# A change to a kernel

A Trainium2 kernel in raw Bass. Each change is traced through the code before it is run; then its result is given, and at the end why.

## The inputs

From the reference program:

~~~python
D_MODEL = 2048
BATCH = 1
SEQ = 256
DEPTH = 1
N_META = 16
BLOCK_Q = 128
ROPE_THETA = 500000.0
EPS = 1e-6
N_DIFF_HEADS = 8
DIFF_HEAD_DIM = 64
DIFF_V_DIM = 2 * DIFF_HEAD_DIM
DIFF_ROT_DIM = DIFF_HEAD_DIM // 4
N_FOX_HEADS = 8
FOX_HEAD_DIM = 128
N_BRANCH = 2
DIFF_QK_W = N_DIFF_HEADS * 2 * DIFF_HEAD_DIM
DIFF_V_W = N_DIFF_HEADS * DIFF_V_DIM
FOX_W = N_FOX_HEADS * FOX_HEAD_DIM
W_IN_SPLITS = (DIFF_QK_W, DIFF_QK_W, DIFF_V_W, FOX_W, FOX_W, FOX_W, N_FOX_HEADS, D_MODEL, D_MODEL)
W_IN_COLS = sum(W_IN_SPLITS)
PEER_HEADS = 8
PEER_N_KEYS = 128
PEER_N_EXPERTS = PEER_N_KEYS * PEER_N_KEYS
PEER_KEY_DIM = 128
PEER_HALF = PEER_KEY_DIM // 2
PEER_TOPK = 16
PEER_CHUNK = 128
kernel_name = 'hybrid_diff_fox_peer_meta'
_drawn_inputs = setup_inputs
def setup_inputs(seed: int = 0) -> dict:
    key = jax.random.key(seed)
    ks = jax.random.split(key, 24)
    f32 = jnp.float32
    nrm = lambda k, shape, sc: jax.random.normal(k, shape, f32) * sc
    L_ = DEPTH
    return {
        'x': nrm(ks[0], (BATCH, SEQ, D_MODEL), 1.0),
        'meta_tokens': nrm(ks[1], (N_META, D_MODEL), 1.0),
        'norm_mix_g': 1.0 + nrm(ks[2], (L_, D_MODEL), 0.02),
        'w_in': nrm(ks[3], (L_, D_MODEL, W_IN_COLS), D_MODEL ** -0.5),
        'b_forget': 2.0 + nrm(ks[4], (L_, N_FOX_HEADS), 0.5),
        'b_gate': nrm(ks[5], (L_, N_BRANCH, D_MODEL), 0.02),
        'diff_q_norm_g': 1.0 + nrm(ks[6], (L_, DIFF_HEAD_DIM), 0.02),
        'diff_k_norm_g': 1.0 + nrm(ks[7], (L_, DIFF_HEAD_DIM), 0.02),
        'fox_q_norm_g': 1.0 + nrm(ks[8], (L_, FOX_HEAD_DIM), 0.02),
        'fox_k_norm_g': 1.0 + nrm(ks[9], (L_, FOX_HEAD_DIM), 0.02),
        'lambda_q1': nrm(ks[10], (L_, DIFF_HEAD_DIM), 0.1),
        'lambda_k1': nrm(ks[11], (L_, DIFF_HEAD_DIM), 0.1),
        'lambda_q2': nrm(ks[12], (L_, DIFF_HEAD_DIM), 0.1),
        'lambda_k2': nrm(ks[13], (L_, DIFF_HEAD_DIM), 0.1),
        'diff_subln_g': 1.0 + nrm(ks[14], (L_, DIFF_V_DIM), 0.02),
        'w_branch_diff': nrm(ks[15], (L_, DIFF_V_W, D_MODEL), DIFF_V_W ** -0.5),
        'w_branch_fox': nrm(ks[16], (L_, FOX_W, D_MODEL), FOX_W ** -0.5),
        'w_out': nrm(ks[17], (L_, D_MODEL, D_MODEL), D_MODEL ** -0.5),
        'norm_peer_g': 1.0 + nrm(ks[18], (L_, D_MODEL), 0.02),
        'peer_w_query': nrm(ks[19], (L_, D_MODEL, PEER_HEADS * PEER_KEY_DIM), D_MODEL ** -0.5),
        'peer_sub_keys': nrm(ks[20], (L_, PEER_HEADS, 2, PEER_N_KEYS, PEER_HALF), PEER_HALF ** -0.5),
        'peer_expert_u': nrm(ks[21], (L_, PEER_N_EXPERTS, D_MODEL), D_MODEL ** -0.5),
        'peer_expert_v': nrm(ks[22], (L_, PEER_N_EXPERTS, D_MODEL), PEER_HEADS ** -0.5),
    }
def setup_inputs(seed=0):
    import zlib
    import numpy as np
    out = dict(_drawn_inputs(seed))
    spreads = {}
    factors = {'b_gate': 5.61,
     'diff_q_norm_g': 3.004,
     'diff_k_norm_g': 3.153,
     'fox_q_norm_g': 17.527,
     'fox_k_norm_g': 18.597,
     'lambda_q1': 6.328,
     'diff_subln_g': 9.302,
     'norm_peer_g': 11.389}
    for name, (base, spread) in spreads.items():
        noise = np.random.default_rng([zlib.crc32(name.encode()), seed]).standard_normal(out[name].shape)
        drawn = base * np.exp(spread * noise) if base else spread * noise
        out[name] = __import__('jax').numpy.asarray(drawn.astype(out[name].dtype))
    for name, factor in factors.items():
        out[name] = (out[name] * factor).astype(out[name].dtype)
    return out
~~~

## The kernel

This version passes the check below. Parts that the changes do not touch are left out, as marked.

~~~python
import numpy as np
from contextlib import ExitStack
import concourse.bass as bass
from concourse import mybir
F32 = mybir.dt.float32
F32R = mybir.dt.float32r
U32 = mybir.dt.uint32
BF16 = mybir.dt.bfloat16
ACT = mybir.ActivationFunctionType
ALU = mybir.AluOpType
AX = mybir.AxisListType
ds = bass.ds
P = 128
D = 2048
KC = D // P
META = 16
T = 256
L = META + T
HEADS = 8
PER_HEAD = 10
NK = 128
TOPK = 16
# ... lines 23 to 29 left out
LAM_INIT = 0.2
HALF = 1024
# ... lines 32 to 35 left out
F_BRANCH = B_W_IN
F_OUT = F_BRANCH + B_BRANCH
F_QUERY = F_OUT + B_OUT
F_U = F_QUERY + B_QUERY
F_V = F_U + B_U
BLOCKS = F_V + B_V
PIECES = [(0, 2), (2, 4), (4, 8), (8, 12), (12, 16)]
STARTS = {a: n for n, (a, b) in enumerate(PIECES)}
QK_AT = {"dq": (0, T), "dk": (T, L), "fq": (T + L, T), "fk": (2 * T + L, L)}
QK_W = 2 * (T + L)
PAIRS = (0, 2, 6, 7, 8, 9)
# ... lines 47 to 52 stand in the diff
FIRST_CONSTS = P + 1
PARAMS = [("g_mix", KC), ("g_peer", KC), ("b_gate", 2 * KC), ("g_dq", 1), ("g_dk", 1), ("g_fq", 1), ("g_fk", 1),
          ("g_sub", 1), ("b_forget", 1), ("lambdas", 256), ("w_forget", KC * HEADS), ("sub_keys", HEADS * NK)]
def columns(table):
    at, out = 0, {}
# ... lines 58 to 62 left out
    at, width = columns(CONSTS)
# ... lines 64 to 92 left out
def spread(ap, dim, n):
    shape = list(ap.shape)
    shape[dim] = n
    return ap.broadcast_to(shape)
class Chain:
    def __init__(self, eng, sem):
        self.eng, self.sem, self.base, self.n = eng, sem, 0, 0
    def link(self, ins, before_max=False):
        self.n += 1
        ins.then_inc(self.sem, 1)
        self.eng.wait_ge(self.sem, self.base + self.n)
        if before_max:
            self.stand(self.n)
# ... lines 106 to 113 stand in the diff
        self.base, self.n = self.start + turns * self.per_turn, 0
def hybrid_layer(nc, stream, u_cols, u_rows, v_rows, x_t, params, consts, h1_rows, gates_at, cum_at, out):
    with ExitStack() as ctx:
        def sb(name, cols, dt=F32):
            return ctx.enter_context(nc.sbuf_tensor(name, [P, cols], dt))
        def sem(name):
            return ctx.enter_context(nc.semaphore(name))
# ... lines 121 to 123 left out
        whi = sb("whi", 4 * HALF, F32R)
        wlo = sb("wlo", 2 * HALF, F32R)
        small = sb("small", 1472)
        psum = ctx.enter_context(nc.psum_tensor("psum", [P, 8 * 512], F32))
        def bank(b, a=0, w=512):
            return psum[:, b * 512 + a:b * 512 + a + w]
# ... lines 130 to 132 left out
            def take(self, w):
                a = self.a
                self.a += w
                assert self.a <= self.b, (self.a, self.b)
                return arena[:, a:a + w]
            def again(self):
                return Region(self.first, self.b)
# ... lines 140 to 147 left out
        xT = low.take(KC * L).rearrange("p (k t) -> p k t", k=KC)
        r_gates = low.sub(2 * KC * T)
        p_sb = low.take(p_w)
        scal = low.take(16)
# ... lines 152 to 155 left out
        c_sb = high.take(c_w)
        C = {n: c_sb[:, a:a + w] for n, (a, w) in c_at.items()}
        C.update({n: p_sb[:, a:a + w] for n, (a, w) in p_at.items()})
        wf = C["w_forget"].rearrange("p (k h) -> p k h", k=KC)
        neg_lam = scal[:, 0:1]
# ... lines 161 to 172 stand in the diff
        qk_std = w1.take(QK_W)
        qk = w1.take(QK_W)
        assert w1.a <= r_work.a + KC * L
        w1.a = w0.a
# ... lines 177 to 180 left out
        vT = [w1.take(L), small[:, T:T + L]]
# ... lines 182 to 205 left out
        best, index, gate_exp = (late.take(TOPK) for n in range(3))
# ... lines 207 to 238 left out
        xhi, xlo = (xr[:, n * KC * L:(n + 1) * KC * L].rearrange("p (k t) -> p k t", k=KC) for n in range(2))
# ... lines 240 to 284 left out
        def f(ap):
            return ap.bitcast(F32)
# ... lines 287 to 289 left out
        bank_free = sem("bank_free")
        low_copied, low_added = sem("x_lo_half_copied"), sem("x_lo_half_added")
        loaded, x_loaded = sem("constants_loaded"), [sem(f"x_loaded{n}") for n in range(4)]
# ... lines 293 to 298 stand in the diff
        forget_abs, cum_done, cum_stored, cum_moved, lam_dots, lam_exp = (
            sem("forget_abs"), sem("cum_done"), sem("cum_stored"), sem("cum_moved"), sem("lambda_dots"),
            sem("lambda_exp"))
# ... lines 302 to 306 left out
        pt_done, pt_ready, pv_done, o_ready = sem("p_transposed"), sem("p_ready"), sem("pv_done"), sem("heads_out")
        sig_done, key_scores, scores_sb = sem("sigmoids"), sem("head_key_scores"), sem("head_scores_in_sbuf")
# ... lines 309 to 311 left out
        padding_set = sem("padding_set")
# ... lines 313 to 332 left out
        def hi_half(act, base, k):
            s = k % 4
            act.wait_ge(landed[s], base * 4 + 16 * (k // 4 + 1))
            nc.scalar.activation(whi[:, s * HALF:(s + 1) * HALF], raw[:, s * HALF:(s + 1) * HALF],
                                 ACT.Copy).then_inc(hi_done, 1)
        def lo_half(dve, base, k):
            s = k % 4
            dve.wait_ge(hi_done, base + k + 1)
            nc.vector.tensor_tensor(wlo[:, k % 2 * HALF:(k % 2 + 1) * HALF], raw[:, s * HALF:(s + 1) * HALF],
                                    f(whi[:, s * HALF:(s + 1) * HALF]), ALU.subtract).then_inc(lo_done, 1)
# ... lines 343 to 349 left out
        def lo_block(dve, b):
# ... lines 351 to 354 left out
            if split:
                for z in range(2):
                    if z:
                        dve.wait_ge(hi_done, 2 * F_U + 2 * b + 2)
                    nc.vector.tensor_tensor(lows[b % 2][:, z], *(t[:, z] for t in halves), ALU.subtract).then_inc(lo_done, 1)
            else:
# ... lines 361 to 379 stand in the diff
                    sp.wait_ge(lo_done, i * 4 + (s + 1))
                    load(i * 4 + (4 + s), s)
            def load_block(b):
                sp.dma_start(slots[b % 3], u_blocks[b] if b < B_U else v_blocks[b - B_U]).then_inc(block_landed[b % 3], 16)
# ... lines 384 to 386 left out
            def move_picks(h):
                sp.wait_ge(picked[1], h + 1)
                if h > 1:
                    sp.wait_ge(moved[h % 2], 64 * (h // 2))
# ... lines 391 to 429 left out
        def _(pe):
# ... lines 431 to 459 left out
            def pair_block(base, k, b_free, b, both, hi, split=None):
                pe.wait_ge(bank_free, b_free)
                first, second = {}, {}
                if split is not None:
                    first, second = ({a - c: split + n + 1 for n, (a, _) in enumerate(PIECES) if c <= a < c + 8}
                                     for c in (0, 8))
                pair_half(base, k, b, both[0:8], hi[0:8], True, False, first)
                pair_half(base, k + 1, b, both[8:16], hi[8:16], False, True, second)
            def mul_block(base, k, b_free, acc, hi, lo, split=None):
                pe.wait_ge(bank_free, b_free)
                first, second = {}, {}
                if split is not None:
                    first, second = ({a - c: split + n + 1 for n, (a, b) in enumerate(PIECES) if c <= a < c + 8}
# ... lines 473 to 514 stand in the diff
                        pe.wait_ge(roped, i + 1)
                        for n, keys in enumerate(KEYS):
                            for c, b in enumerate((3, 6)):
# ... lines 518 to 547 left out
                    if p in (8, 9):
                        j = p - 8
                        pe.wait_ge(pt_ready, i * 2 + j + 1)
                        pe.wait_ge(o_ready, i * 2 + j + 1)
                        pe.wait_ge(v_ready, i * 2 + j + 1)
                        if j:
                            mm(bank(7, 0, T), C["mean128"], o_sq, start=True, stop=True).then_inc(o_ms, 1)
                        mm(bank(2, j * T, T), v[j][:, 0:P], pT[j][:, 0:T], start=True, stop=False)
                        mm(bank(2, j * T + P - META, META + P), v[j][:, P:2 * P], pT[j][:, T:T + META + P],
# ... lines 557 to 562 stand in the diff
                base = i * 4 + 2 * F_BRANCH
                pair_half(base, 2 * q, 2 + q % 2, both[0:8], hi[0:8], True, True, split[0])
                pair_half(base, 2 * q + 1, q % 2, both[8:16], hi[8:16], True, True, split[1])
# ... lines 566 to 682 left out
            def last_value_block(c):
# ... lines 684 to 692 left out
                for n in range(4):
                    last = mm(psum[0:TS, (4 + n) * 512:(5 + n) * 512], Whi[q][:, P:TD], lo_w[n], start=False, stop=True,
                              skip_group_check=True)
                    if n % 2:
                        last.then_inc(low_products, 1)
                for n in range(4):
# ... lines 699 to 701 left out
                    mm(bank(n), Whi[q][:, 0:P], lo_w[n], start=False, stop=True,
                       skip_group_check=True).then_inc(last_products, 1)
            last_value_block(B_V - 1)
        @block.scalar
        def _(act):
# ... lines 707 to 741 stand in the diff
                        hi_half(act, i * 20, 2 * p + 4)
                        A(sm[:, 18:19], C["eps"], ACT.Sqrt)
                    act.wait_ge(half_done, i * 20 + 2 * p + 2)
# ... lines 745 to 773 stand in the diff
                            last = A(rope_a[a:a + 32, :], qk[b:b + 32, 0:T + L], ACT.Copy)
                        last.then_inc(rot_done, 1)
                    if p in (2, 4):
                        q, k = (("dq", "dk"), ("fq", "fk"))[p // 2 - 1]
# ... lines 778 to 781 left out
                        A(qk_std[:, at:at + n], bank(3 if p == 2 else 4, 0, L), ACT.Sqrt,
                          bias=eps).then_inc(head_std, 1)
                    if p in (5, 6):
# ... lines 785 to 788 left out
                        for c in ((0, 1), (2,))[j]:
                            act.wait_ge(masked, i * 3 + c + 1)
                            for n, keys in enumerate(KEYS):
                                s = prob[c][:, n * KEYS[0]:n * KEYS[0] + keys]
                                last = A(s, s, ACT.Exp, scale=-1.0, bias=neg_max[:, 2 * c + n:2 * c + n + 1],
                                         accum_out=zsum[:, 2 * c + n:2 * c + n + 1])
                            last.then_inc(exped, 1)
                    if p in (8, 9):
                        j = p - 8
                        act.wait_ge(pv_done, i * 2 + j + 1)
                        if j == 0:
# ... lines 800 to 805 stand in the diff
                    act.wait_ge(heads_normed, HEADS)
# ... lines 807 to 815 stand in the diff
                A(br[j], bank(2 * (1 - j) + q, T, T), ACT.Copy).then_inc(low_copied, 1)
            def branch_hi(i, m):
# ... lines 818 to 823 stand in the diff
                    sigmoids(i, q)
                    branch_hi(i, 2 * q)
                    branch_hi(i, 2 * q + 1)
# ... lines 827 to 838 left out
            with act.Fori(0, B_OUT // 2) as i:
                for q in range(2):
                    for j in range(2):
                        act.wait_ge(half_done, i * 4 + (2 * F_OUT + 2 * q + j + 1))
                        if j:
                            act.wait_ge(bank_free, i * 2 + (F_OUT + q + 3))
                            A(h2_sq[:, ds(i * 2 + q, 1), :], h1T[:, ds(i * 2 + q, 1), :], ACT.Square
                              ).then_inc(sq_done, 1)
                        hi_half(act, i * 4 + 2 * F_OUT, 2 * q + 4 + j)
            act.wait_ge(ms_done, 2)
            A(rstd2, bank(7, 0, T), ACT.Sqrt, bias=eps).then_inc(std_done, 1)
# ... lines 850 to 863 stand in the diff
                if h == 0:
                    act.wait_ge(split_lo, 20)
                if h == 3:
# ... lines 867 to 870 left out
            def route_scores(t):
                act.wait_ge(scores_sb, t // 2 + 1)
                act.wait_ge(sc_taken, t + 1)
                A(sc, st[:, t // 2, 1 - t % 2, :, :], ACT.Copy).then_inc(sc_ready, 1)
# ... lines 875 to 932 left out
            for j in range(2):
                act.wait_ge(low_products, j + 1)
                A(low_rows[0:TS, j * HALF:(j + 1) * HALF], psum[TS:P, 2048 + j * HALF:2048 + (j + 1) * HALF],
                  ACT.Copy).then_inc(low_sb, 1)
            for n in range(4):
                act.wait_ge(last_products, n + 1)
                A(arena[:, n * 512:(n + 1) * 512], bank(n), ACT.Copy).then_inc(out_sb, 1)
                if n % 2:
                    act.wait_ge(res_sb, n // 2 + 1)
                    act.dma_start(out[P:TD, n // 2 * HALF:(n // 2 + 1) * HALF],
# ... lines 943 to 948 stand in the diff
            pool.dma_start(cum_at, fg[2][0:HEADS, :]).then_inc(cum_stored, 16)
            pool.wait_ge(cum_stored, 16)
            pool.dma_start(cum_keys, cum_at.rearrange("h t -> (h t)").unsqueeze(0).broadcast_to([P, HEADS * L])
# ... lines 952 to 971 left out
            for h in range(HEADS):
                pool.wait_ge(o_ready, 2 * h + 1)
                pool.dma_start(blank[:, h * width:(h + 1) * width].rearrange("p (a n) -> p a n", n=P),
                               spread(zeros.unsqueeze(1), 1, width // P)).then_inc(zeroed, 16)
                if h == 0:
# ... lines 977 to 982 stand in the diff
                s = row_buffer(n)
                if n >= RING:
                    pool.wait_ge(row_used, n - (RING if n <= ROWS else 2) + 1)
# ... lines 986 to 989 left out
            def scatter(b, at, gate):
                pool.indirect_dma_start(every, bass.IndirectOffsetOnAxis(at.bitcast(U32), 0), gate, None,
                                        compute_op=ALU.add).then_inc(scattered[b], 16)
# ... lines 993 to 1024 left out
            for n in range(ROWS, 2 * ROWS):
                gather(n)
        @block.vector
# ... lines 1028 to 1082 stand in the diff
                                                  qk_std[:, at:at + n], ALU.mult, ALU.mult)
                def mask_max(c, b, mask):
                    for n, keys in enumerate(KEYS):
                        a = n * KEYS[0]
                        last = V.tensor_tensor_reduce(out=prob[c][:, a:a + keys], in0=bank(b, a, keys),
                                                      in1=mask[:, a:a + keys], scale=-1.0, scalar=3e38,
# ... lines 1089 to 1107 stand in the diff
                        if (p, j) == (3, 1):
                            normed_piece("dq")
                            normed_piece("dk").then_inc(head_normed, 1)
                        if (p, j) == (4, 1):
# ... lines 1112 to 1115 left out
                            V.tensor_tensor(qk[:, 0:T + L], rope_b, rope_a, ALU.add).then_inc(roped, 1)
# ... lines 1117 to 1155 left out
                            V.scalar_tensor_tensor(o, o, C["g_sub"], o_std, ALU.mult, ALU.mult
                                                   ).then_inc(heads_normed, 1)
                        if (p, j) in ((7, 1), (8, 1)):
# ... lines 1159 to 1161 left out
                            V.tensor_copy(pT[c][:, 0:T], bank(b, 0, T))
                            V.tensor_copy(pT[c][:, T + META:T + META + P], bank(b, T, P))
                            V.tensor_copy(pT[c][0:META, T:T + META], psum[0:META, b * 512 + 4 * P - META:b * 512 + 4 * P])
# ... lines 1165 to 1170 stand in the diff
                dve.wait_ge(split_hi, count + n + 1)
                V.tensor_tensor(ylo[:, a:b, :], src, f(yhi[:, a:b, :]), ALU.subtract).then_inc(split_lo, 1)
            dve.wait_ge(heads_normed, HEADS)
            for n, (a, b) in enumerate(PIECES):
                piece_lo(oT[:, a % HEADS:a % HEADS + b - a, 0 if a >= HEADS else 1, :], n, 5)
            def merge_product(i, q, j):
                dve.wait_ge(half_done, i * 4 + (2 * F_BRANCH + 2 * q + j + 1))
                if j == 0:
                    lo_half(dve, i * 4 + 2 * F_BRANCH, 2 * q + 2)
                    dve.wait_ge(sig_done, i * 2 + q + 1)
# ... lines 1181 to 1389 left out
    dq, dk, dv, fq, fk, fv, wf, ga, gb = (w_in[:, a:b] for a, b in zip(cuts[:-1], cuts[1:]))
# ... lines 1391 to 1393 left out
    dq, dk = (w.reshape(D, HEADS, P)[:, :, turned].reshape(D, n) for w in (dq, dk))
# ... lines 1395 to 1400 left out
    first = cols.reshape(KC, P, F_U, P).transpose(2, 1, 0, 3).reshape(F_U, P, D)
# ... lines 1402 to 1405 left out
    for at, part in ((0, first), (F_U, u[0:2])):
# ... lines 1407 to 1409 left out
    x_t = np.ascontiguousarray(tokens.T.reshape(KC, P, L).transpose(1, 0, 2).reshape(P, KC * L))
    at, width = columns(PARAMS)
    params = np.zeros((P, width), np.float32)
# ... lines 1413 to 1418 left out
    put("g_dq", np.tile(inputs["diff_q_norm_g"][0][half], 2)[:, None])
# ... lines 1420 to 1437 left out
    gates_at = nc.dram_tensor("gates", (P, NK, TD), F32, kind="Internal").ap()
# ... lines 1439 to 1443 left out
~~~

## The check

Each version is built for the chip and then run in the instruction-level simulator with its race detector on. The run must end, and the outputs must be finite and agree with the reference within bounds. A version can fail by a data race, a semaphore race, a deadlock, NaN or inf, wrong values, a read of memory that it has not written, or a refusal by the build. The simulator fills memory that was never written with NaN and refuses most reads of bytes that still belong to an earlier tile. The race detector takes semaphore waits and drains, with what follows from them, as order. Queue order serves between TensorE's matmuls and transposes, except in the row-tile case below; on another engine it does not order a compute instruction's write after an earlier compute instruction's read, whatever the distance. It also counts as data races, when nothing orders them, two engines on one PSUM bank and 32-partition quadrant, reads included; two matmuls from different row tiles of one tiling mode into one bank and quadrant; and two Pool instructions in which different Q7 cores both read or both write the same 16 partitions, the cores being counted from each operand's start partition. A wait on an engine's compute instruction covers its earlier compute instructions. Most reads of SBUF or PSUM bytes last written under another tensor's name are refused, padding included.

## Change 1, to the kernel above

~~~diff
--- before.py
+++ after.py
@@ -47,6 +47,7 @@
 KEYS = (META + P, META + 2 * P)
 SC_W = sum(KEYS)
 PT_W = 2 * P + META + P + META
+WF_LO, WF_W = 32, 32 + HEADS
 CONSTS = [("mean2048", P), ("eps", 1), ("rope_cos", T + L), ("rope_sin", T + L), ("mask", SC_W), ("mean64", P),
           ("mean128", P), ("ident", P), ("one", 1),
           ("iota16", TOPK), ("token", 2), ("coef", 4)]
@@ -106,8 +107,8 @@
     def stand(self, n):
         n %= 32
         self.eng.memset(self.spare[:, n:n + 1], 0.0)
-    def enter(self, i, per_turn):
-        self.start = self.base + self.n
+    def enter(self, i, per_turn, first=0):
+        self.start = self.base + self.n - first * per_turn
         self.base, self.n, self.per_turn = self.start + i * per_turn, 0, per_turn
     def leave(self, turns):
         assert self.n == self.per_turn, (self.n, self.per_turn)
@@ -161,12 +162,14 @@
         gates = r_gates.again().take(2 * KC * T).rearrange("p (g t) -> p g t", g=2 * KC)
         oT = r_o.again().take(2 * HEADS * T).rearrange("p (h j t) -> p h j t", h=HEADS, j=2)
         w0 = r_work.again()
-        hn = w0.take(KC * L).rearrange("p (k t) -> p k t", k=KC)
+        w0.take(KC * L)
         rstd0 = w0.take(L)
         fg = [w0.take(L) for _ in range(4)]
         lam_t = w0.take(64)
-        sums = [small[:, n * L:(n + 1) * L] for n in range(4)]
-        wf_hi, wf_lo = (whi[:, 3 * HALF + n * P:3 * HALF + (n + 1) * P] for n in range(2))
+        x_sq = r_gates.again().take(KC * L).rearrange("p (n k t) -> p n k t", n=4, k=KC // 4)
+        wf_all = whi[:, HALF:HALF + WF_W * KC].rearrange("p (k c) -> p k c", c=WF_W)
+        wf_hi, wf_pad, wf_lo = wf_all[:, :, 0:HEADS], wf_all[:, :, HEADS:WF_LO], wf_all[:, :, WF_LO:WF_W]
+        factor, factor_q = rstd0[:, 0:L], rstd0[:, META:L]
         w1 = r_work.again()
         qk_raw = w1.take(QK_W)
         qk_sq = w1.take(QK_W)
@@ -293,6 +296,8 @@
         first_loaded, params_loaded, sums_done = sem("first_constants_loaded"), sem("params_loaded"), sem("sums_done")
         wf_split, wf_rest = sem("forget_weights_hi"), sem("forget_weights_lo")
         sq_done, ms_done, std_done = sem("squares_done"), sem("mean_square_done"), sem("std_done")
+        g_loaded, squared, gates_scaled, forget_low = (
+            sem("norm_weights_loaded"), sem("head_squares"), sem("gates_scaled"), sem("forget_low_rows"))
         h2_weighted, h1_summed = sem("h2_weighted"), sem("h1_squares_summed")
         normed, split_hi, split_lo = sem("normed"), sem("x_hi_done"), sem("x_lo_done")
         forget_ps, forget_z, forget_e = sem("forget_logits"), sem("forget_z"), sem("forget_ln")
@@ -361,19 +366,23 @@
                 nc.vector.tensor_tensor(lows[b % 2], *halves, ALU.subtract).then_inc(lo_done, 2)
         @block.sync
         def _(sp):
-            for k in range(0, KC, 4):
-                sp.dma_start(xT[:, k:k + 4, :].rearrange("p k t -> p (k t)"),
-                             x_t[:, k * L:(k + 4) * L]).then_inc(x_loaded[k // 4], 16)
-                if k == 0:
-                    sp.dma_start(c_sb[:, 0:FIRST_CONSTS], consts[:, 0:FIRST_CONSTS]).then_inc(first_loaded, 16)
+            def load_x(n):
+                sp.dma_start(xT[:, 4 * n:4 * n + 4, :].rearrange("p k t -> p (k t)"),
+                             x_t[:, 4 * n * L:4 * (n + 1) * L]).then_inc(x_loaded[n], 16)
             def load(h, s):
                 sp.dma_start(raw[:, s * HALF:(s + 1) * HALF], stream[ds(h, 1), :, :].rearrange("a p n -> (a p) n")
                              ).then_inc(landed[s], 16)
-            for s in range(2):
-                load(s, s)
-            sp.dma_start(p_sb, params).then_inc(params_loaded, 16)
+            load_x(0)
+            sp.dma_start(p_sb[:, 0:KC], params[:, 0:KC]).then_inc(g_loaded, 16)
+            load(0, 0)
+            load_x(1)
+            load_x(2)
+            load(1, 1)
+            load_x(3)
+            sp.dma_start(c_sb[:, 0:FIRST_CONSTS], consts[:, 0:FIRST_CONSTS]).then_inc(first_loaded, 16)
             for s in range(2, 4):
                 load(s, s)
+            sp.dma_start(p_sb[:, KC:], params[:, KC:]).then_inc(params_loaded, 16)
             sp.dma_start(c_sb[:, FIRST_CONSTS:], consts[:, FIRST_CONSTS:]).then_inc(loaded, 16)
             with sp.Fori(0, F_U // 2 - 1) as i:
                 for s in range(4):
@@ -473,42 +482,44 @@
                                      for c in (0, 8))
                 mul_half(base, k, acc, hi[0:8], lo[0:8], True, False, first)
                 mul_half(base, k + 1, acc, hi[8:16], lo[8:16], False, True, second)
-            pe.wait_ge(first_loaded, 16)
-            for n in range(4):
-                pe.wait_ge(sums_done, n + 1)
-                last = mm(bank(7, 0, L), C["mean2048"], sums[n], start=n == 0, stop=n == 3)
-            last.then_inc(ms_done, 1)
-            pe.wait_ge(wf_rest, 1)
-            for k in range(KC):
-                if k in STARTS:
-                    pe.wait_ge(split_lo, STARTS[k] + 1)
-                for n, (w, x) in enumerate(((wf_hi, xhi), (wf_hi, xlo), (wf_lo, xhi))):
-                    last = mm(psum[0:HEADS, 6 * 512:6 * 512 + L], w[:, k * HEADS:(k + 1) * HEADS], x[:, k, :],
-                              start=k == 0 and n == 0, stop=k == KC - 1 and n == 2)
-            last.then_inc(forget_ps, 1)
-            pe.wait_ge(loaded, 16)
             kv = ([xhi[:, k, :] for k in range(KC)], [xlo[:, k, :] for k in range(KC)])
             qg = ([x_both[:, k, :, META:L] for k in range(KC)], [xhi[:, k, META:L] for k in range(KC)])
-            with pe.Fori(0, HEADS) as i:
-                def piece(name, a=0, w=None):
-                    at, n = QK_AT[name]
-                    return qk[:, at + a:at + (n if w is None else a + w)]
-                def sq(name):
-                    at, n = QK_AT[name]
-                    return qk_sq[:, at:at + n]
+            def factor_and_forget():
+                pe.wait_ge(first_loaded, 16)
+                pe.wait_ge(sums_done, 1)
+                for n in range(4):
+                    last = mm(bank(7, 0, L), C["mean2048"], x_sq[:, 0, n, :], start=n == 0, stop=n == 3)
+                last.then_inc(ms_done, 1)
+                pe.wait_ge(wf_rest, 1)
+                for k in range(KC):
+                    mm(psum[0:WF_W, 6 * 512:6 * 512 + L], wf_all[:, k, :], xhi[:, k, :], start=k == 0, stop=k == KC - 1,
+                       skip_group_check=True)
+                    last = mm(psum[0:HEADS, 6 * 512:6 * 512 + L], wf_hi[:, k, :], xlo[:, k, :], start=False, stop=k == KC - 1,
+                              skip_group_check=True)
+                last.then_inc(forget_ps, 1)
+                pe.wait_ge(loaded, 16)
+            def piece(name, a=0, w=None):
+                at, n = QK_AT[name]
+                return qk[:, at + a:at + (n if w is None else a + w)]
+            def sq(name):
+                at, n = QK_AT[name]
+                return qk_sq[:, at:at + n]
+            def head(i, first):
                 for p in range(PER_HEAD):
                     wide = p in (1, 3, 4, 5)
                     if wide:
                         mul_block(i * 20, 2 * p, i * PER_HEAD + p + 1, bank(p % 2, 0, L), *kv)
                     else:
-                        pair_block(i * 20, 2 * p, i * PER_HEAD + p + 1, p % 2, *qg)
+                        pair_block(i * 20, 2 * p, i * PER_HEAD + p + 1, p % 2, *qg, 0 if first and p == 0 else None)
+                    if first and p == 1:
+                        factor_and_forget()
                     if p == 2:
-                        pe.wait_ge(bank_free, i * PER_HEAD + 4)
+                        pe.wait_ge(squared, i * 4 + 2)
                         pe.wait_ge(o_ready, i * 2 + 1)
                         mm(bank(2, 0, T), C["mean64"], sq("dq"), start=True, stop=True)
                         mm(bank(3, 0, L), C["mean64"], sq("dk"), start=True, stop=True).then_inc(head_ms, 1)
                     if p == 4:
-                        pe.wait_ge(bank_free, i * PER_HEAD + 6)
+                        pe.wait_ge(squared, i * 4 + 4)
                         mm(bank(2, T, T), C["mean128"], sq("fq"), start=True, stop=True)
                         mm(bank(4, 0, L), C["mean128"], sq("fk"), start=True, stop=True).then_inc(head_ms, 1)
                     if p == 5:
@@ -557,6 +568,9 @@
                            start=False, stop=False)
                         mm(bank(2, j * T + T - META, META), v[j][:, 2 * P:3 * P], pT[j][:, T + META + P:PT_W],
                            start=False, stop=True).then_inc(pv_done, 1)
+            head(0, True)
+            with pe.Fori(1, HEADS) as i:
+                head(i, False)
             hi, both = [yhi[:, k, :] for k in range(KC)], [y_both[:, k] for k in range(KC)]
             def branch_block(i, q, split):
                 pe.wait_ge(bank_free, i * 2 + (F_BRANCH + q + 1))
@@ -707,35 +721,40 @@
             A = nc.scalar.activation
             ch = Chain(act, act_s)
             eps = C["eps"]
-            for k in range(0, KC, 4):
-                act.wait_ge(x_loaded[k // 4], 16)
-                A(hn[:, k:k + 4, :], xT[:, k:k + 4, :], ACT.Square).then_inc(sq_done, 1)
-            hi_half(act, 0, 0)
+            act.nop().then_inc(bank_free, 2)
+            act.nop().then_inc(o_ready, 1)
+            act.wait_ge(g_loaded, 16)
+            for n, (a, b) in enumerate(PIECES):
+                act.wait_ge(x_loaded[a // 4], 16)
+                for k in range(a, b):
+                    last = A(xhi[:, k, :], xT[:, k, :], ACT.Identity, scale=C["g_mix"][:, k:k + 1])
+                last.then_inc(split_hi, 1)
+                if n == 1:
+                    hi_half(act, 0, 0)
+                if n == 3:
+                    hi_half(act, 0, 1)
+            hi_half(act, 0, 2)
+            hi_half(act, 0, 3)
             act.wait_ge(first_loaded, 16)
             A(scal[:, 8:9], C["eps"], ACT.Sqrt)
-            act.wait_ge(ms_done, 1)
-            A(rstd0, bank(7, 0, L), ACT.Sqrt, bias=eps).then_inc(std_done, 1)
-            act.wait_ge(params_loaded, 16)
-            A(wf_hi, C["w_forget"], ACT.Copy).then_inc(wf_split, 1)
-            hi_half(act, 0, 1)
-            act.nop().then_inc(bank_free, 2)
-            act.nop().then_inc(o_ready, 1)
-            for a, b in PIECES:
-                act.wait_ge(normed, b)
-                A(xhi[:, a:b, :], hn[:, a:b, :], ACT.Copy).then_inc(split_hi, 1)
-            hi_half(act, 0, 2)
-            z8 = fg[0][0:HEADS, :]
-            act.wait_ge(forget_ps, 1)
-            hi_half(act, 0, 3)
-            A(z8, psum[0:HEADS, 6 * 512:6 * 512 + L], ACT.Identity, bias=C["b_forget"][0:HEADS, :]).then_inc(forget_z, 1)
-            act.wait_ge(lam_dots, 1)
-            A(scal[:, 4:6], scal[:, 2:4], ACT.Exp).then_inc(lam_exp, 1)
-            act.wait_ge(forget_abs, 1)
-            ch.link(A(fg[2][0:HEADS, :], fg[1][0:HEADS, :], ACT.Exp))
-            A(fg[3][0:HEADS, :], fg[2][0:HEADS, :], ACT.Ln, bias=C["one"][0:HEADS, 0:1]).then_inc(forget_e, 1)
-            act.wait_ge(padding_set, 1)
-            with act.Fori(0, HEADS) as i:
-                names = ["dq", "dk", "fq", "fk"]
+            def token_factor():
+                act.wait_ge(params_loaded, 16)
+                A(wf_hi, wf, ACT.Copy)
+                A(wf_pad.rearrange("p k (r h) -> p k r h", h=HEADS), spread(wf.unsqueeze(2), 2, WF_LO // HEADS - 1),
+                  ACT.Copy).then_inc(wf_split, 1)
+                hi_half(act, 0, 4)
+                act.wait_ge(ms_done, 1)
+                A(rstd0, bank(7, 0, L), ACT.Sqrt, bias=eps).then_inc(std_done, 1)
+            def forget_gates():
+                A(fg[3][0:HEADS, :], psum[WF_LO:WF_W, 6 * 512:6 * 512 + L], ACT.Copy).then_inc(forget_low, 1)
+                act.wait_ge(lam_dots, 1)
+                A(scal[:, 4:6], scal[:, 2:4], ACT.Exp).then_inc(lam_exp, 1)
+                act.wait_ge(forget_abs, 1)
+                ch.link(A(fg[2][0:HEADS, :], fg[1][0:HEADS, :], ACT.Exp))
+                A(fg[3][0:HEADS, :], fg[2][0:HEADS, :], ACT.Ln, bias=C["one"][0:HEADS, 0:1]).then_inc(forget_e, 1)
+                act.wait_ge(padding_set, 1)
+            names = ["dq", "dk", "fq", "fk"]
+            def head(i, first):
                 for p in range(PER_HEAD):
                     if p == 9:
                         act.wait_ge(half_done, i * 20 + 2 * p + 1)
@@ -745,29 +764,31 @@
                     if p in (0, 2):
                         at, n = QK_AT[names[p]]
                         A(qk_raw[:, at:at + n], bank(p % 2, T, T), ACT.Copy).then_inc(low_copied, 1)
-                    elif p < 4:
-                        at, n = QK_AT[names[p]]
-                        A(qk_raw[:, at:at + n], bank(p % 2, 0, n), ACT.Copy)
-                        A(qk_sq[:, at:at + n], bank(p % 2, 0, n), ACT.Square).then_inc(bank_free, 1)
-                    elif p < 6:
-                        A(vT[p - 4], bank(p % 2, 0, L), ACT.Copy).then_inc(bank_free, 1)
-                    else:
+                    elif p > 5:
                         g = i * 4 + (p - 6)
-                        A(gates[:, ds(g, 1), :].rearrange("p a t -> p (a t)"), bank(p % 2, T, T), ACT.Identity,
-                          bias=C["b_gate"][:, ds(g, 1)]).then_inc(low_copied, 1)
+                        A(gates[:, ds(g, 1), :].rearrange("p a t -> p (a t)"), bank(p % 2, T, T), ACT.Copy
+                          ).then_inc(low_copied, 1)
                     if p == 9:
                         act.wait_ge(o_ms, i + 1)
                         A(o_std, bank(7, 0, T), ACT.Sqrt, bias=eps).then_inc(o_std_done, 1)
-                    for j in range(2):
-                        if (p, j) != (9, 0):
-                            hi_half(act, i * 20, 2 * p + 4 + j)
-                    if p in PAIRS:
-                        act.wait_ge(low_added, i * len(PAIRS) + (PAIRS.index(p) + 1))
-                        if p < 4:
-                            at, n = QK_AT[names[p]]
-                            A(qk_sq[:, at:at + n], qk_raw[:, at:at + n], ACT.Square).then_inc(bank_free, 1)
+                    if first and p == 0:
+                        token_factor()
+                    elif not (first and p == 1):
+                        for j in range(2):
+                            if (p, j) != (9, 0):
+                                hi_half(act, i * 20, 2 * p + 4 + j)
+                    if p < 4:
+                        if p % 2:
+                            act.wait_ge(bank_free, i * PER_HEAD + p + 3)
                         else:
-                            act.nop().then_inc(bank_free, 1)
+                            act.wait_ge(low_added, i * 2 + (p // 2 + 1))
+                        at, n = QK_AT[names[p]]
+                        A(qk_sq[:, at:at + n], qk_raw[:, at:at + n], ACT.Square).then_inc(squared, 1)
+                    if first and p == 1:
+                        act.wait_ge(forget_ps, 1)
+                        for k in range(5, 8):
+                            hi_half(act, 0, k)
+                        forget_gates()
                     if p == 4:
                         act.wait_ge(head_normed, i * 2 + 1)
                         for a, b in ((0, 32), (32, 0), (64, 96), (96, 64)):
@@ -800,6 +821,9 @@
                             A(o_sq, bank(2, 0, T), ACT.Square)
                         A(oT[:, ds(i, 1), j, :].rearrange("p a t -> p (a t)"), bank(2, j * T, T),
                           ACT.Copy).then_inc(o_ready, 1)
+            head(0, True)
+            with act.Fori(1, HEADS) as i:
+                head(i, False)
             act.wait_ge(o_ready, 2 * HEADS + 1)
             for a, b in PIECES:
                 if a == HEADS:
@@ -807,9 +831,10 @@
                 A(yhi[:, a:b, :], oT[:, a % HEADS:a % HEADS + b - a, 0 if a >= HEADS else 1, :],
                   ACT.Copy).then_inc(split_hi, 1)
             def sigmoids(i, q):
-                gs = [gates[:, ds(i * 2 + q + KC * n, 1), :].rearrange("p a t -> p (a t)") for n in range(2)]
-                A(gs[0], gs[0], ACT.Sigmoid)
-                A(gs[1], gs[1], ACT.Sigmoid).then_inc(sig_done, 1)
+                for n in range(2):
+                    g = gates[:, ds(i * 2 + q + KC * n, 1), :].rearrange("p a t -> p (a t)")
+                    last = A(g, g, ACT.Sigmoid, bias=C["b_gate"][:, ds(i * 2 + q + KC * n, 1)])
+                last.then_inc(sig_done, 1)
             def branch_low(i, m):
                 q, j = m // 2, m % 2
                 act.wait_ge(bank_free, i * 2 + (F_BRANCH + q + 2))
@@ -818,6 +843,7 @@
                 act.wait_ge(half_done, i * 4 + (2 * F_BRANCH + m + 1))
                 branch_low(i, m)
                 hi_half(act, i * 4 + 2 * F_BRANCH, m + 4)
+            act.wait_ge(gates_scaled, 4 * HEADS)
             last = B_BRANCH // 2 - 1
             with act.Fori(0, last) as i:
                 for q in range(2):
@@ -850,14 +876,14 @@
             act.wait_ge(rows_ps, 1)
             A(rows[:, D + HALF:2 * D], bank(0, 0, HALF), ACT.Copy).then_inc(rows_act, 1)
             for a, b in PIECES:
-                act.wait_ge(normed, KC + b)
+                act.wait_ge(normed, b)
                 A(zhi[:, a:b], h2[:, a:b, :].rearrange("p k (g t) -> p k g t", t=TS), ACT.Copy).then_inc(split_hi, 1)
             act.wait_ge(rows_ps, 3)
             A(rows[:, 0:D], bank(2, 0, D), ACT.Copy)
             A(rows[:, D:D + HALF], bank(6, 0, HALF), ACT.Copy).then_inc(rows_act, 1)
             act.wait_ge(rows_act, 2)
             act.dma_start(h1_rows, rows).then_inc(rows_out, 16)
-            act.wait_ge(normed, 2 * KC)
+            act.wait_ge(normed, KC)
             A(x_twice, spread(h2[:, :, TD:T].unsqueeze(2), 2, 2), ACT.Copy).then_inc(x_doubled, 1)
             def head_scores(h):
                 act.wait_ge(key_scores, h + 1)
@@ -943,6 +969,10 @@
                                   res[0:TS, n // 2 * HALF:(n // 2 + 1) * HALF]).then_inc(stored, 16)
         @block.gpsimd
         def _(pool):
+            for n in range(4):
+                pool.wait_ge(x_loaded[n], 16)
+                at = xT[:, 4 * n:4 * n + 4, :]
+                nc.gpsimd.tensor_tensor(x_sq[:, n], at, at, ALU.mult).then_inc(sq_done, 1)
             nc.gpsimd.memset(padded, 0.0).then_inc(padding_set, 1)
             nc.gpsimd.memset(zeros, 0.0).then_inc(zero_set, 1)
             pool.wait_ge(cum_done, 1)
@@ -977,6 +1007,10 @@
                     pool.wait_ge(loaded, 16)
                     pool.wait_ge(cum_moved, 48)
                 mask_head(h)
+                for p in range(6, PER_HEAD):
+                    g = gates[:, h * 4 + p - 6, :]
+                    pool.wait_ge(bank_free, h * PER_HEAD + p + 3)
+                    nc.gpsimd.tensor_tensor(g, g, factor_q, ALU.mult).then_inc(gates_scaled, 1)
             pool.wait_ge(zeroed, 16 * HEADS)
             every = gates_at.rearrange("p c t -> (p c t)").unsqueeze(1)
             def gather(n):
@@ -1028,55 +1062,58 @@
         def _(dve):
             V = nc.vector
             ch = Chain(dve, dve_s)
-            for n in range(4):
-                dve.wait_ge(sq_done, n + 1)
-                V.tensor_reduce(sums[n], hn[:, 4 * n:4 * n + 4, :].rearrange("p k t -> p t k"), AX.X,
-                                ALU.add).then_inc(sums_done, 1)
-            lo_half(dve, 0, 0)
-            dve.wait_ge(std_done, 1)
-            ch.link(V.reciprocal(rstd0, rstd0))
-            def x_lo(n):
-                a, b = PIECES[n]
+            dve.wait_ge(g_loaded, 16)
+            for n, (a, b) in enumerate(PIECES):
                 dve.wait_ge(split_hi, n + 1)
-                V.tensor_tensor(xlo[:, a:b, :], hn[:, a:b, :], f(xhi[:, a:b, :]), ALU.subtract).then_inc(split_lo, 1)
-            dve.wait_ge(params_loaded, 16)
-            for n, (a, b) in enumerate(PIECES):
                 for k in range(a, b):
-                    V.scalar_tensor_tensor(hn[:, k, :], xT[:, k, :], C["g_mix"][:, k:k + 1], rstd0, ALU.mult,
-                                           ALU.mult).then_inc(normed, 1)
-                if n:
-                    x_lo(n - 1)
-                else:
-                    dve.wait_ge(wf_split, 1)
-                    V.tensor_tensor(wf_lo, C["w_forget"], f(wf_hi), ALU.subtract).then_inc(wf_rest, 1)
-            x_lo(len(PIECES) - 1)
+                    last = V.scalar_tensor_tensor(xlo[:, k, :], xT[:, k, :], C["g_mix"][:, k:k + 1], f(xhi[:, k, :]), ALU.mult,
+                                                  ALU.subtract)
+                last.then_inc(split_lo, 1)
+                if n == 2:
+                    lo_half(dve, 0, 0)
             lo_half(dve, 0, 1)
-            for n in range(2):
-                a = C["lambdas"][:, n * 128:n * 128 + 64]
-                b = C["lambdas"][:, n * 128 + 64:n * 128 + 128]
-                last = V.tensor_tensor_reduce(out=lam_t, in0=a, in1=b, scale=1.0, scalar=0.0, op0=ALU.mult,
-                                              op1=ALU.add, accum_out=scal[:, 2 + n:3 + n])
-                if n == 0:
-                    ch.link(last)
-            last.then_inc(lam_dots, 1)
-            ch.link(V.tensor_scalar(C["g_dq"], C["g_dq"], 64 ** -0.5, None, ALU.mult))
-            ch.link(V.tensor_scalar(C["g_fq"], C["g_fq"], 128 ** -0.5, None, ALU.mult))
-            ch.link(V.tensor_scalar(C["g_sub"], C["g_sub"], 1.0 - LAM_INIT, None, ALU.mult))
-            dve.wait_ge(loaded, 16)
-            dve.wait_ge(lam_exp, 1)
-            ch.link(V.tensor_tensor(scal[:, 6:7], scal[:, 4:5], scal[:, 5:6], ALU.subtract))
-            ch.link(V.tensor_scalar(neg_lam, scal[:, 6:7], -1.0, -LAM_INIT, ALU.mult, ALU.add))
-            z, a_, e_, l_ = (fg[n][0:HEADS, :] for n in range(4))
-            dve.wait_ge(forget_z, 1)
-            ch.link(V.tensor_scalar(a_, z, -1.0, None, ALU.mult))
-            V.tensor_tensor(a_, a_, z, ALU.min).then_inc(forget_abs, 1)
-            dve.wait_ge(forget_e, 1)
-            ch.link(V.tensor_scalar(z, z, 0.0, None, ALU.min))
-            ch.link(V.tensor_tensor(z, z, l_, ALU.subtract))
-            V.tensor_tensor_scan(e_, C["one"][0:HEADS, :].broadcast_to([HEADS, L]), z, 0.0, ALU.mult, ALU.add).then_inc(cum_done, 1)
-            dve.wait_ge(padding_set, 1)
-            with dve.Fori(0, HEADS) as i:
-                ch.enter(i, 10)
+            def square_pairs():
+                for n in (0, 2):
+                    dve.wait_ge(sq_done, n + 2)
+                    ch.link(V.tensor_tensor(x_sq[:, n], x_sq[:, n], x_sq[:, n + 1], ALU.add))
+            def square_sum():
+                V.tensor_tensor(x_sq[:, 0], x_sq[:, 0], x_sq[:, 2], ALU.add).then_inc(sums_done, 1)
+                dve.wait_ge(wf_split, 1)
+                V.tensor_tensor(wf_lo, wf, f(wf_hi), ALU.subtract).then_inc(wf_rest, 1)
+                dve.wait_ge(params_loaded, 16)
+                for n in range(2):
+                    a = C["lambdas"][:, n * 128:n * 128 + 64]
+                    b = C["lambdas"][:, n * 128 + 64:n * 128 + 128]
+                    last = V.tensor_tensor_reduce(out=lam_t, in0=a, in1=b, scale=1.0, scalar=0.0, op0=ALU.mult,
+                                                  op1=ALU.add, accum_out=scal[:, 2 + n:3 + n])
+                    if n == 0:
+                        ch.link(last)
+                last.then_inc(lam_dots, 1)
+                ch.link(V.tensor_scalar(C["g_dq"], C["g_dq"], 64 ** -0.5, None, ALU.mult))
+                ch.link(V.tensor_scalar(C["g_fq"], C["g_fq"], 128 ** -0.5, None, ALU.mult))
+                ch.link(V.tensor_scalar(C["g_sub"], C["g_sub"], 1.0 - LAM_INIT, None, ALU.mult))
+            def token_factor():
+                dve.wait_ge(std_done, 1)
+                ch.link(V.reciprocal(rstd0, rstd0))
+            def forget_gates():
+                z, a_, e_, l_ = (fg[n][0:HEADS, :] for n in range(4))
+                dve.wait_ge(forget_low, 1)
+                ch.link(V.tensor_tensor(z, psum[0:HEADS, 6 * 512:6 * 512 + L], l_, ALU.add))
+                ch.link(V.tensor_tensor(z, z, factor[0:HEADS, :], ALU.mult))
+                ch.link(V.tensor_scalar(z, z, C["b_forget"][0:HEADS, :], None, ALU.add))
+                ch.link(V.tensor_scalar(a_, z, -1.0, None, ALU.mult))
+                V.tensor_tensor(a_, a_, z, ALU.min).then_inc(forget_abs, 1)
+                dve.wait_ge(lam_exp, 1)
+                ch.link(V.tensor_tensor(scal[:, 6:7], scal[:, 4:5], scal[:, 5:6], ALU.subtract))
+                ch.link(V.tensor_scalar(neg_lam, scal[:, 6:7], -1.0, -LAM_INIT, ALU.mult, ALU.add))
+                dve.wait_ge(forget_e, 1)
+                ch.link(V.tensor_scalar(z, z, 0.0, None, ALU.min))
+                ch.link(V.tensor_tensor(z, z, l_, ALU.subtract))
+                dve.wait_ge(loaded, 16)
+                V.tensor_tensor_scan(e_, C["one"][0:HEADS, :].broadcast_to([HEADS, L]), z, 0.0, ALU.mult,
+                                     ALU.add).then_inc(cum_done, 1)
+                dve.wait_ge(padding_set, 1)
+            def head(i, first):
                 def normed_piece(name):
                     at, n = QK_AT[name]
                     return V.scalar_tensor_tensor(qk[:, at:at + n], qk_raw[:, at:at + n], C["g_" + name],
@@ -1089,19 +1126,41 @@
                                                       op0=ALU.add, op1=ALU.min,
                                                       accum_out=neg_max[:, 2 * c + n:2 * c + n + 1])
                     last.then_inc(masked, 1)
+                def evict(p):
+                    if p in PAIRS:
+                        dve.wait_ge(low_copied, i * len(PAIRS) + (PAIRS.index(p) + 1))
+                        if p < 4:
+                            at = QK_AT["dq" if p == 0 else "fq"][0]
+                            into = qk_raw[:, at:at + T]
+                        else:
+                            into = gates[:, ds(i * 4 + (p - 6), 1), :].rearrange("p a t -> p (a t)")
+                        V.tensor_tensor(into, bank(p % 2, 0, T), into, ALU.add).then_inc(bank_free, 1)
+                        if p < 4:
+                            dve.wait_ge(bank_free, i * PER_HEAD + p + 3)
+                            V.tensor_tensor(into, into, factor_q, ALU.mult).then_inc(low_added, 1)
+                    else:
+                        at = QK_AT["dk" if p == 1 else "fk"][0]
+                        into = qk_raw[:, at:at + L] if p < 4 else vT[p - 4]
+                        V.tensor_tensor(into, bank(p % 2, 0, L), factor, ALU.mult).then_inc(bank_free, 1)
                 for p in range(PER_HEAD):
                     for j in range(2):
                         dve.wait_ge(half_done, i * 20 + 2 * p + j + 1)
+                        if first and (p, j) == (1, 1):
+                            evict(1)
                         if (p, j) != (7, 0):
                             lo_half(dve, i * 20, 2 * p + j + 2)
-                        if j and p in PAIRS:
-                            dve.wait_ge(low_copied, i * len(PAIRS) + (PAIRS.index(p) + 1))
-                            if p < 4:
-                                at = QK_AT["dq" if p == 0 else "fq"][0]
-                                into = qk_raw[:, at:at + T]
-                            else:
-                                into = gates[:, ds(i * 4 + (p - 6), 1), :].rearrange("p a t -> p (a t)")
-                            V.tensor_tensor(into, bank(p % 2, 0, T), into, ALU.add).then_inc(low_added, 1)
+                        if first and p < 2:
+                            if (p, j) == (0, 0):
+                                square_pairs()
+                            if (p, j) == (0, 1):
+                                square_sum()
+                            if (p, j) == (1, 0):
+                                token_factor()
+                                evict(0)
+                            if (p, j) == (1, 1):
+                                forget_gates()
+                        elif j:
+                            evict(p)
                         if (p, j) == (3, 0):
                             dve.wait_ge(head_std, i * 2 + 1)
                             ch.link(V.reciprocal(qk_std[:, 0:T + L], qk_std[:, 0:T + L]))
@@ -1165,6 +1224,10 @@
                             a = (7 * 512 + 4 * P if c == 0 else 6 * 512 + P) - META
                             V.tensor_copy(pT[c][0:META, T + META + P:PT_W], psum[0:META, a:a + META]
                                           ).then_inc(pt_ready, 1)
+            head(0, True)
+            with dve.Fori(1, HEADS) as i:
+                ch.enter(i, 10, 1)
+                head(i, False)
                 ch.leave(HEADS)
             def piece_lo(src, n, count):
                 a, b = PIECES[n]
~~~

### Trace

1. Diff, in order.
   - Constants: `WF_LO, WF_W` = 32, 40.
   - `Chain.enter` gains `first`.
   - Buffers: `hn`, `sums` go. `x_sq` sits in `r_gates`, `wf_all` in `whi` from column 1024, `factor` is `rstd0`.
   - Semaphores: `g_loaded`, `squared`, `gates_scaled`, `forget_low`.
   - Sync: loads reordered, `params` split at column KC.
   - PE: `factor_and_forget` inside head 0 (banks 7 and 6), `head` peeled, waits on `squared`.
   - ACT: `xhi` straight from `xT`, `token_factor`, `forget_gates`, no eviction of wide blocks, bias moved to the sigmoids, `normed` waits less KC.
   - Pool: squares of x, scaling of `gates`.
   - DVE: `xlo` from `xT`, `square_pairs`, `square_sum`, `token_factor`, `forget_gates`, `evict`, peeled head.

2. `Chain`. Head 0 makes its links without `enter`, on top of the setup's N. `enter(i, 10, 1)` sets start = N+10-10 = N, so i=1 gives base N+10 and i=7 gives N+70. `leave(8)` gives N+80. The values continue.

3. Space. `x_sq` is 16*272 = 4352 columns inside 8192. `wf_all` is 40*16 = 640 columns, 1024 to 1663 of `whi`, inside slot 1. Could that overwrite live half 1? ACT reaches `A(wf_hi, wf, ACT.Copy)` after `act.wait_ge(half_done, ...)` with value 2, so PE has finished half 1; PE's low product there needs DVE's `wlo`, hence DVE's read of slot 1. Slot 1 is written again by `hi_half(act, 0, 5)` after `forget_ps`. That closes both sides.

4. x path. Pieces (0,2),(2,4) use `x_loaded[0]`, the others 1, 2, 3. `g_mix` is the first PARAMS entry and `p_sb[:, 0:KC]` is awaited by `g_loaded`. DVE waits `split_hi` n+1, which carries the x load. PE's p=0 pair block is given split 0: waits of 1, 2, 3 in the first half and 4, 5 in the second, so `xlo` is ready. The weighting is linear and the factor is applied after the product, so values agree.

5. Deadlock in head 0? ACT converts halves 0 to 3 first. DVE makes low halves 2 and 3 at (0,0) and (0,1), so PE can run p=1 with `bank_free` >= 2. `square_sum` needs `wf_split`, which ACT gives after half 2. ACT converts half 4 before it waits for `ms_done`; PE gets `sums_done` and `wf_rest` from DVE. DVE at (1,0) takes half 4 (`hi_done` 5), then `std_done`. At (1,1) `evict(1)` brings `bank_free` to 4, which ACT's dk square awaits, before `lo_half` needs half 5. PE's `forget_ps` needs neither. ACT then converts 5, 6, 7. No cycle.

6. Counts. `bank_free`: 2 from ACT's nop, then 10 per head from DVE. DVE's own wait i*10+p+3 is 3 at (0,0), 5 at (0,2), 75 at (7,2), each including its own increment. PE's first wait is on the nop, so DVE's increment cannot precede it. `squared` is 4 per head: PE waits 2 and 4, then 30 and 32. `low_added` is 2 per head: ACT waits 1, 2, ..., 16. `gates_scaled` ends at 32.

7. Forget product in bank 6. The 40-column matmul starts rows 0 to 39; the 8-column one accumulates on rows 0 to 7. Both use K=128, so no different row tiles. `wf_pad` fills columns 8 to 31 by 3 copies of 8, so no weight is unwritten. ACT reads rows 32 to 39, and DVE reads rows 0 to 7 after `forget_low`: ordered, and different quadrants besides.

8. Pool. Both inputs of the x square are the same SBUF tile, and each core reads and writes its own partitions. The gate scaling waits `bank_free` h*10+p+3, 9 for (0,6) and 82 for (7,9), after DVE's add; `factor_q` precedes that. ACT's sigmoids wait for 32. The earlier use of the region, `x_sq`, is read by PE before p=6. Closed.

9. DVE now writes `qk_raw` and `vT`. dk read by ACT for the square waits for `bank_free`; DVE's later read waits for `head_std`, which follows from the squares. Rewriting in the next head comes after `half_done`, and PE has waited on `roped`. The reader of `vT` is in lines left out; the `bank_free` value it could use is unchanged.

10. Constants, reader by reader. `FIRST_CONSTS = P + 1` covers `mean2048` and `eps` only. "one" lies in the second DMA, `sp.dma_start(c_sb[:, FIRST_CONSTS:], ...).then_inc(loaded, 16)`. ACT reads it in `A(fg[3][0:HEADS, :], fg[2][0:HEADS, :], ACT.Ln, bias=C["one"][0:HEADS, 0:1])`. Which wait covers it? The old DVE ran `dve.wait_ge(loaded, 16)` before incrementing `forget_abs`, and ACT's Ln followed `forget_abs`. The new DVE has `dve.wait_ge(loaded, 16)` after `dve.wait_ge(forget_e, 1)`, and `forget_e` is raised by that very Ln.

11. Other routes to ACT before the Ln. Its waits are `g_loaded`, `x_loaded`, `landed`, `first_loaded`, `params_loaded`, `half_done` 2 and 4, `ms_done`, `low_added` 1, `bank_free` 4, `forget_ps`, `lam_dots`, `forget_abs`, and `act_s` 1 from its own chain. PE's `pe.wait_ge(loaded, 16)` comes after the matmul that raises `forget_ps`, and halves 0 to 3 precede it. DVE up to `forget_abs` waits `params_loaded`, `std_done`, `forget_low`, `half_done` up to 4: none carries `loaded`. `padding_set` is awaited after the Ln, and Pool has not waited for `loaded` before it.

12. Could `landed[1]` at 32, from a DMA issued later on the same queue, cover it? The Trainium skill's page on DMA bandwidth and descriptors says completion is not FIFO per issuing engine and only the full semaphore count shows that a transfer's data landed. So the DMA's write of "one" and ACT's read are unordered. In simulated time the bytes very likely have landed, so NaN is improbable.

13. Weighing. Space, counts, accumulation and progress close. The one open pair is the write of `c_sb` "one" by the second constants DMA against ACT's Ln bias read, and it lacks an ordering wait on every schedule. The forecast is a data race report. The residual doubt is whether the detector treats a later transfer on the queue as cover.

Verdict before the run: it fails with a data race (chance of passing: 12 in 100).

### Result

The version passed the check. It also gave the right result on a Trainium2 chip.

## Why change 1 passed

A near version deadlocked:

~~~text
DeadlockException: Deadlock detected!
simulate(): machine quiescent with 45 timeline(s) still parked — deadlock:
  core 0 I-10721: parked on SemWait { wait: SyncWait { sync_type: semaphore, id: 108, ant_name: Some("lo_done"), wait_mode: sem_ge_reg, wait_value: None, wait_reg: Some("SP_tmp_91") }, receive_overhead_ns: 0 }
  core 0 I-2311: parked on SemWait { wait: SyncWait { sync_type: semaphore, id: 134, ant_name: Some("x_lo_done"), wait_mode: sem_ge_imm, wait_value: Some(16), wait_reg: None }, receive_overhead_ns: 29 }
~~~

From that version to this one:

~~~diff
--- before.py
+++ after.py
@@ -877,5 +877,5 @@
             A(rows[:, D + HALF:2 * D], bank(0, 0, HALF), ACT.Copy).then_inc(rows_act, 1)
             for a, b in PIECES:
-                act.wait_ge(normed, KC + b)
+                act.wait_ge(normed, b)
                 A(zhi[:, a:b], h2[:, a:b, :].rearrange("p k (g t) -> p k g t", t=TS), ACT.Copy).then_inc(split_hi, 1)
             act.wait_ge(rows_ps, 3)
@@ -884,5 +884,5 @@
             act.wait_ge(rows_act, 2)
             act.dma_start(h1_rows, rows).then_inc(rows_out, 16)
-            act.wait_ge(normed, 2 * KC)
+            act.wait_ge(normed, KC)
             A(x_twice, spread(h2[:, :, TD:T].unsqueeze(2), 2, 2), ACT.Copy).then_inc(x_doubled, 1)
             def head_scores(h):
~~~

The place most easily broken is the semaphore count of `normed`. The change removes the DVE loop whose `scalar_tensor_tensor` into `hn` ended in `.then_inc(normed, 1)`, KC = 16 increments. What remains is evidently the h2 stage's 16 (its lines are not printed). ACT's later waits therefore had to drop by 16: `act.wait_ge(normed, b)` and `act.wait_ge(normed, KC)`.

The near version kept `normed, KC + b`. Its first piece waits for 18 while 16 is the most that arrives, so no `zhi` copy runs and `split_hi` stops. The message fits: `x_lo_done` (`split_lo`) is awaited at 16. The fourth group of five pieces is 16 to 20, in line with `split_lo, 20` at the head scores, so 15 had arrived. The `lo_done` waiter uses an SP register and is likely the stalled loads behind it. The message does not name `normed`; that link comes from the code. The second hunk would have waited for 32, but the first stops ACT before it (not run alone).

The constant "one" is also covered. ACT waits for `landed[0]` at 32 in `hi_half(act, 0, 4)`, and that load is issued on SP after the second constants DMA. Both span 128 partitions, so all 16 engines. The Trainium skill's DMA page says each engine's increment lands only after every earlier write from that engine.

The trace in hindsight. The forecast was wrong. Step 12 failed: it cited "completion is not FIFO per issuing engine" and assumed that this holds whatever the transfers' shapes. The page's case is a later k = 1 DMA after a k = 16 one. Here `load` fills `raw` over 128 partitions and `c_sb[:, FIRST_CONSTS:]` spans 128 as well, so k = 16 for both. The same page's strongly ordered increment then makes the full later count cover the earlier writes on each engine. Step 12 named `landed[1]`; `landed[0]` at 32, in `token_factor`, already serves. Step 11 listed `landed` among ACT's waits but did not see that it covers "one". It also left out DVE's `hi_done` 5 at (1,0), which carries the same cover to `forget_abs`. Step 13's "lacks an ordering wait on every schedule" is therefore false. That the detector accepts this order is likely from the pass; the message does not say.

Step 1 noted "`normed` waits less KC", but no later step visited it. Counting the removed `.then_inc(normed, 1)` over 16 values of k against `normed, b` and `normed, KC` would have shown the offset to be needed and right.

To carry over. When a change deletes a block that increments a semaphore reused later, and nothing replaces its increments, lower every later wait by the deleted count. Before calling a DMA's data unordered behind a later full count from the same queue, compare the engine counts: if the later one runs on all 16 engines, its strongly ordered increments cover the earlier writes.
